# A change to a kernel

A Trainium2 kernel in Tile for eight cores. Each change is traced through the code before it is run; then its result is given, and at the end why.

## The inputs

From the reference program:

~~~python
D_MODEL = 1024
BATCH = 1
SEQ = 512
DEPTH = 2
N_ATT_HEADS = 8
HEAD_DIM = 64
ATT_W = N_ATT_HEADS * HEAD_DIM
N_IDX_HEADS = 4
IDX_DIM = HEAD_DIM
INDEX_TOPK_MAX = 256
Q_BLOCK = 128
D_SSM = D_MODEL
SSM_HEAD_DIM = 64
N_SSM_HEADS = D_SSM // SSM_HEAD_DIM
N_GROUPS = 2
D_STATE = 128
CONV_K = 4
CHUNK = 128
CONV_CH = D_SSM + 2 * N_GROUPS * D_STATE
ROPE_THETA = 10000.0
EPS = 1e-6
NEG = -1e30
IN_SIZES = (ATT_W, HEAD_DIM, HEAD_DIM, ATT_W,
            N_IDX_HEADS * IDX_DIM, IDX_DIM, N_IDX_HEADS,
            D_SSM, CONV_CH, N_SSM_HEADS,
            D_MODEL, D_MODEL)
N_IN = sum(IN_SIZES)
kernel_name = 'hybrid_dsa_ssd_gated_merge_adaln'
_drawn_inputs = setup_float32
def setup_float32(seed: int = 0) -> dict:
    key = jax.random.key(0)
    ks = jax.random.split(key, 16)
    f32 = jnp.float32
    x = jax.random.normal(ks[0], (BATCH, SEQ, D_MODEL), f32)
    c = jax.random.normal(ks[1], (BATCH, D_MODEL), f32)
    w_ada = jax.random.normal(ks[2], (DEPTH, D_MODEL, 3 * D_MODEL), f32) * (0.5 * D_MODEL ** -0.5)
    b_ada = jax.random.normal(ks[3], (DEPTH, 3 * D_MODEL), f32) * 0.02
    norm_g = 1.0 + 0.05 * jax.random.normal(ks[4], (DEPTH, D_MODEL), f32)
    w_in = jax.random.normal(ks[5], (DEPTH, D_MODEL, N_IN), f32) * D_MODEL ** -0.5
    conv_w = jax.random.normal(ks[6], (DEPTH, CONV_K, CONV_CH), f32) * CONV_K ** -0.5
    conv_b = jax.random.normal(ks[7], (DEPTH, CONV_CH), f32) * 0.02
    dt0 = jnp.exp(jax.random.uniform(ks[8], (DEPTH, N_SSM_HEADS), f32, math.log(1e-3), math.log(1e-1)))
    dt_bias = dt0 + jnp.log(-jnp.expm1(-dt0))
    a_log = jnp.log(jax.random.uniform(ks[9], (DEPTH, N_SSM_HEADS), f32, 1.0, 16.0))
    d_skip = 1.0 + 0.1 * jax.random.normal(ks[10], (DEPTH, N_SSM_HEADS), f32)
    ssm_norm_g = 1.0 + 0.05 * jax.random.normal(ks[11], (DEPTH, D_SSM), f32)
    w_branch_a = jax.random.normal(ks[12], (DEPTH, ATT_W, D_MODEL), f32) * ATT_W ** -0.5
    w_branch_s = jax.random.normal(ks[13], (DEPTH, D_SSM, D_MODEL), f32) * D_SSM ** -0.5
    w_out = jax.random.normal(ks[14], (DEPTH, D_MODEL, D_MODEL), f32) * D_MODEL ** -0.5
    final_g = 1.0 + 0.05 * jax.random.normal(ks[15], (D_MODEL,), f32)
    return {'x': x, 'c': c, 'w_ada': w_ada, 'b_ada': b_ada, 'norm_g': norm_g, 'w_in': w_in,
            'conv_w': conv_w, 'conv_b': conv_b, 'dt_bias': dt_bias, 'a_log': a_log, 'd_skip': d_skip,
            'ssm_norm_g': ssm_norm_g, 'w_branch_a': w_branch_a, 'w_branch_s': w_branch_s,
            'w_out': w_out, 'final_g': final_g}
def setup_float32(seed=0):
    import zlib
    import numpy as np
    out = dict(_drawn_inputs(seed))
    spreads = {}
    factors = {'b_ada': 2.943, 'norm_g': 3.164, 'conv_b': 8.0, 'd_skip': 3.542, 'ssm_norm_g': 4.864}
    for name, (base, spread) in spreads.items():
        noise = np.random.default_rng([zlib.crc32(name.encode()), seed]).standard_normal(out[name].shape)
        drawn = base * np.exp(spread * noise) if base else spread * noise
        out[name] = __import__('jax').numpy.asarray(drawn.astype(out[name].dtype))
    for name, factor in factors.items():
        out[name] = (out[name] * factor).astype(out[name].dtype)
    return out
def setup_inputs():
    return {k: jnp.asarray(v).astype(jnp.bfloat16) for k, v in setup_float32(0).items()}
~~~

## The kernel

This version passes the check below. Parts that the changes do not touch are left out, as marked.

~~~python
import numpy as np
import ml_dtypes
from concourse import mybir, bass
A = mybir.AluOpType
F = mybir.ActivationFunctionType
AX = mybir.AxisListType
BF = mybir.dt.bfloat16
F32 = mybir.dt.float32
F32R = mybir.dt.float32r
G8 = [list(range(8))]
def input_shard_spec():
    s = ("core_a", "core_b", "hbm")
    return {"x": (None, s, None), "w_ada": (None, None, s)}
def _tables():
    L, hd = 512, 64
    inv = 10000.0 ** (-np.arange(0, hd, 2, dtype=np.float32) / hd)
    ang = np.arange(L, dtype=np.float32)[:, None] * inv.astype(np.float32)[None, :]
    ang = np.concatenate([ang, ang], -1)
    cos, sin = np.cos(ang), np.sin(ang)
    sgn = np.concatenate([-np.ones(32), np.ones(32)]).astype(np.float32)
    rope = np.stack([cos, sin * sgn[None]], 1).astype(np.float32)
    ropeT = np.stack([cos.T, (sin * sgn[None]).T], 1)
# ... lines 23 to 31 left out
def kernel(tc, ins, outs):
    nc = tc.nc
    V, S, T, P, SY = nc.vector, nc.scalar, nc.tensor, nc.gpsimd, nc.sync
# ... lines 35 to 46 left out
    with ExitStack() as es:
# ... lines 48 to 50 left out
        pc = es.enter_context(tc.psum_pool(name="pc", bufs=4))
        pss = es.enter_context(tc.psum_pool(name="ps", bufs=4))
        es.enter_context(tc.manual_schedule(engines={mybir.EngineType.SP, mybir.EngineType.PE, mybir.EngineType.DVE, mybir.EngineType.Activation, mybir.EngineType.Pool}))
        def cps(name):
            return pc.tile([128, 512], F32, name=name, tag="c")
        def sps(name):
            return pss.tile([128, 512], F32, name=name, tag="s")
        def exchange(stream, *items):
            with tc.collective(replica_groups=G8, shared_outs=[d for d, *_ in items], sems=len(items), stream=stream) as cc:
                for i, (d, s_, kind, pat) in enumerate(items):
                    cc.remote_dma_broadcast_einops(d, s_, remote_sem=cc.sems[i], **{kind: pat})
                for i, (d, *_) in enumerate(items):
                    cc.wait_inc(cc.sems[i], 16, acquire=[d])
        AG = ("repeat", "R p f -> S p R f")
        A2A = ("rearrange", "R p (S f) -> S p R f")
        def load(dst, src, step):
            for k in range(0, dst.shape[1], step):
                SY.dma_start(out=dst[:, k:k + step], in_=src[:, k:k + step])
        def kp(src):
            return src.rearrange("(k p) n -> p k n", p=128)
        stg = cp.tile([72, 128], BF, name="stg")
        stb = cp.tile([48, 128], BF, name="stb")
        brow = cp.tile([1, 2, 3, 128], BF, name="brow")
        cst = cp.tile([128, 5, 128], BF, name="cst")
        warm = cp.tile([1, 8], F32, name="warm")
# ... lines 76 to 78 left out
        S.dma_start(out=cst[:, 0], in_=cst_d[:, 0, :])
        wada = [wp.tile([128, 8, 384], BF, name=f"wada{l}", tag="wo1", bufs=1) for l in range(2)]
        load(wada[0], kp(ins["w_ada"][0]), 4)
        xr = ap.tile([64, 1024], BF, name="xr", tag="fc", bufs=5)
        S.dma_start(out=xr[:], in_=ins["x"][0])
        identf_t = cp.tile([128, 128], F32, name="identf")
        S.dma_start(out=stg[8:24, :], in_=ins["norm_g"].rearrange("l (k p) -> (l k) p", p=128))
        S.dma_start(out=stg[24:72, :], in_=ins["b_ada"].rearrange("l (k p) -> (l k) p", p=128))
        S.dma_start(out=identf_t[:], in_=idf_d[:, :])
        S.dma_start(out=cst[:, 1:5], in_=cst_d[:, 1:5, :])
        grp = pid // 4
        offs = [pid * 128, 1024 + grp * 128, 1280 + grp * 128]
        hp = cp.tile([128, 3, 2, 2], BF, name="hp")
        rope = cp.tile([64, 2, 64], F32, name="rope")
        causal = cp.tile([128, 256], F32, name="causal")
        ropeT = cp.tile([64, 2, 512], F32, name="ropeT")
        W = [{}, {}]
        def load_loc(l, halves=(0, 1)):
            w = W[l]
            wl = kp(w_in[l])
            if 0 in halves:
                w["loc"] = wp.tile([128, 8, 468], BF, name="wloc", tag="wloc", bufs=1)
            for kh in halves:
                ks = slice(kh * 4, kh * 4 + 4)
                for c0, c1, o in ((0, 324, 1152), (324, 452, 512), (452, 468, 4036)):
                    SY.dma_start(out=w["loc"][:, ks, c0:c1], in_=wl[:, ks, o:o + c1 - c0])
        def load_bc(l):
            W[l]["bc"] = wp.tile([128, 8, 512], BF, name="wbc", tag="wbc", bufs=1)
            load(W[l]["bc"], kp(w_in[l])[:, :, 3524:4036], 4)
        def load_col(l, a, b):
            if a == 0:
                W[l]["col"] = wp.tile([128, 8, 640], BF, name="wcol", tag="wcol", bufs=1)
            for c0, o, n in [(0, 2500 + pid * 128, 128), (128, 1476 + pid * 128, 128), (256, pid * 64, 64), (320, 640 + pid * 64, 64),
                             (384, 4052 + pid * 128, 128), (512, 5076 + pid * 128, 128)][a:b]:
                load(W[l]["col"][:, :, c0:c0 + n], kp(w_in[l])[:, :, bass.ds(o, n)], 8 if l == 0 else 4)
        gscr = cp.tile([1, 8], F32, name="gscr")
        gscb = cp.tile([1, 8], BF, name="gscb")
        def gate_on(apx):
            SY.dma_start(out=gscr[0:1, 0:1] if apx.dtype == F32 else gscb[0:1, 0:2], in_=apx)
        def load_out(l, nm):
# ... lines 119 to 121 left out
            if nm == "o":
                ts = [ap.tile([128, 4, 1024], BF, name="wo0", tag="hall1"), wp.tile([128, 4, 1024], BF, name="wo1", tag="wo1", bufs=1)]
            else:
                ts = [wp.tile([128, nk, 1024], BF, name="w" + nm, tag="w" + nm, bufs=1)]
# ... lines 126 to 134 left out
        identf = identf_t[:]
        identb = cst[:, 0, :]
        u1b, t2b, negdup = cst[:, 1, :], cst[:, 2, :], cst[:, 3, :]
        onesf_t = cp.tile([128, 128], F32, name="onesf")
        P.memset(onesf_t[:], 1.0)
        onesf = onesf_t[:]
        maskz = cp.tile([128, 2, 256], BF, name="maskz")
        P.memset(maskz[:], 0.0)
        wz = maskz[:].rearrange("p a b -> p (a b)")
        zrow = cp.tile([1, 128], BF, name="zrow")
        V.memset(zrow[:], 0.0)
        onesb = cp.tile([1, 512], BF, name="onesb")
        V.memset(onesb[:], 1.0)
        def trans(dst_ps, src, ident):
            T.transpose(dst_ps, src, ident)
        pT = pc.tile([128, 128], BF, name="pT", tag="c")
        trans(pT[:, 0:8], stg[0:8, :], identb[0:8, 0:8])
        cT = cp.tile([128, 8], F32, name="cT")
        V.tensor_copy(cT[:], pT[:, 0:8])
        th = cp.tile([128, 8], F32, name="th")
        S.activation(th[:], cT[:], F.Tanh, scale=0.5)
        sc = cp.tile([128, 8], F32, name="sc")
        sqr = ap.tile([64, 1024], BF, name="sqr", tag="fc", bufs=5)
        ssq0 = cp.tile([64, 1], F32, name="ssq0")
# ... lines 159 to 161 left out
        schl = cp.tile([128, 8, 2], BF, name="schl")
        V.tensor_copy(schl[:, :, 0], sc[:])
        V.tensor_tensor(schl[:, :, 1], sc[:], schl[:, :, 0], A.subtract)
        xT_ps = pc.tile([128, 8, 64], BF, name="xT_ps", tag="c")
        for k in range(8):
            trans(xT_ps[:, k], xr[:, k * 128:(k + 1) * 128], identb[0:64, 0:64])
        xT = ap.tile([128, 8, 64], F32, name="xT", tag="xT", bufs=2)
        V.tensor_copy(xT[:], xT_ps[:])
        prB = cp.tile([128, 48], F32, name="prB")
        hpf = cp.tile([128, 3, 2, 2], F32, name="hpf")
        Dc = cp.tile([128, 2], F32, name="Dc")
        browh = cp.tile([1, 2, 3, 128], BF, name="browh")
        mhalf = cp.tile([128, 1], F32, name="mhalf")
        V.memset(mhalf[:], -0.5)
        def rs_bcast(ms_of, n, width, name):
            ms = ap.tile([64, width], F32, name=name + "ms", tag="ms")
            V.tensor_scalar(ms[:], ms_of, 1.0 / n, 1e-6, A.mult, A.add)
            rs = ap.tile([64, width], F32, name=name + "rs", tag="rs")
            P.tensor_tensor(rs[:], ms[:], mhalf[0:64, :].to_broadcast([64, width]), A.pow)
            return rs
        def bcast_rows(rs, width, name, mk=cps):
            rb = mk(name + "rb")
            for j in range(width):
                T.matmul(rb[:, j * 64:(j + 1) * 64], lhsT=rs[:, j:j + 1].to_broadcast([64, 128]), rhs=identf[0:64, 0:64], start=True, stop=True)
            return rb
        def warmup(n):
            wps = cps("wps")
            for _ in range(n):
                T.matmul(wps[:], lhsT=wz[:, 0:128], rhs=wz[:], start=True, stop=True)
        moda = []
        def small_loads():
            for i in range(3):
                SY.dma_start(out=stb[24 + i * 8:32 + i * 8, :], in_=conv_w.rearrange("l t c -> (l t) c")[:, bass.ds(offs[i], 128)])
                SY.dma_start(out=brow[0:1, :, i, :], in_=conv_b[:, bass.ds(offs[i], 128)].unsqueeze(0))
            for i, n in enumerate(("dt_bias", "a_log", "d_skip")):
                SY.dma_start(out=hp[:, i], in_=ins[n][:, bass.ds(pid * 2, 2)].unsqueeze(0).to_broadcast([128, 2, 2]))
            SY.dma_start(out=stb[0:16, :], in_=ins["ssm_norm_g"].rearrange("l (k p) -> (l k) p", p=128))
            SY.dma_start(out=stb[16:24, :], in_=ins["final_g"].rearrange("(k p) -> k p", p=128))
        def modulation(l):
            mps = pss.tile([128, 6], F32, name="mps", tag="s")
            for m in range(3):
                for k in range(8):
                    T.matmul(mps[:, m * 2:m * 2 + 2], lhsT=wada[l][:, k, m * 128:(m + 1) * 128], rhs=schl[:, k, :], start=(k == 0), stop=(k == 7))
            modl = cp.tile([128, 3], F32, name=f"modl{l}")
            V.tensor_reduce(modl[:], mps[:].rearrange("p (a b) -> p a b", b=2), axis=AX.X, op=A.add)
            if l == 0:
                gate_on(modl[0:1, 0:1])
            ma = cp.tile([128, 8, 3], F32, name=f"moda{l}")
            exchange("m", (ma[:], modl[:], *AG))
            moda.append(ma)
# ... lines 212 to 214 left out
        prT_ps = pc.tile([128, 72], BF, name="prT_ps", tag="c")
        trans(prT_ps[:], stg[:], identb[0:72, 0:72])
        prT = cp.tile([128, 72], F32, name="prT")
# ... lines 218 to 220 left out
        xh = ap.tile([128, 8, 64], F32, name="xh", tag="fc", bufs=5)
# ... lines 222 to 225 left out
        for hf in range(2):
# ... lines 227 to 229 left out
        mod = cp.tile([128, 2, 24], F32, name="mod")
        A1 = cp.tile([128, 2, 8], F32, name="A1")
        gate = cp.tile([128, 2, 8], F32, name="gate")
        def mod_finish(l):
            V.tensor_tensor(mod[:, l].rearrange("p (r m) -> p r m", m=3), moda[l][:],
                            prT[:, 24 + 24 * l:48 + 24 * l].rearrange("p (r m) -> p r m", m=3), A.add)
            V.scalar_tensor_tensor(A1[:, l], mod[:, l, 8:16], 1.0, prT[:, 8 + 8 * l:16 + 8 * l], A.add, A.mult)
            V.tensor_scalar(gate[:, l], mod[:, l, 16:24], 0.5, None, A.mult)
        def late_params():
            ps_ = pc.tile([128, 48], BF, name="prB_ps", tag="c")
            trans(ps_[:], stb[:], identb[0:48, 0:48])
            V.tensor_copy(hpf[:], hp[:])
            S.activation(hpf[:, 1], hpf[:, 1], F.Exp)
            V.tensor_copy(Dc[0:64, :], hpf[0:64, 2, :, 0])
            V.tensor_copy(Dc[64:128, :], hpf[64:128, 2, :, 1])
            V.tensor_scalar(browh[:], brow[:], 0.5, None, A.mult)
            V.tensor_scalar(hpf[:, 1], hpf[:, 1], -1.0, None, A.mult)
            prps.append(ps_)
        prps = []
        def late_params2():
            V.tensor_copy(prB[:, 0:24], prps[0][:, 0:24])
            V.tensor_scalar(prB[:, 24:48], prps[0][:, 24:48], 0.5, None, A.mult)
        def bc(apx):
            return apx.unsqueeze(2).to_broadcast([128, apx.shape[1], 64])
        def rowsum(dst, sq, ks):
            for k in ks:
                T.matmul(dst, lhsT=sq[:, k], rhs=onesf[:, 0:1] if sq.dtype == F32 else t2b[:, 127:128], start=(k == ks[0]), stop=(k == ks[-1]))
        def split_hl(src, dst):
            V.tensor_copy(dst[:, 0], src)
            V.tensor_tensor(dst[:, 1], src, dst[:, 0], A.subtract)
        def projT(ps_of, wt, cs, ks, rhs, np_, first=0, last=None):
            last = last or (lambda c, k: k == ks[-1])
            for c in cs:
                for k in ks:
                    T.matmul(ps_of(c), lhsT=wt(k, c * 128), rhs=rhs[:, 0:np_, k, :], start=(k == first), stop=last(c, k))
        dgs = {}
        def build_dg(l, i):
            dg = ap.tile([128, 4, 128], F32R if l == 0 else BF, name="dg", tag="dg", bufs=3)
            col = 24 + i * 8 + l * 4
            for t in range(4):
                if l == 0 and i != 2:
                    S.activation(dg[:, t], identf, F.Copy, scale=prB[:, col + t:col + t + 1])
                else:
                    P.tensor_scalar(dg[:, t], identf, prB[:, col + t:col + t + 1], None, A.mult)
            dgs[i] = dg
        xsum = [None]
        xdz = []
        TK = [[9, 4, 6, 1, 2, 1, 1, 1, 1], [3, 3, 7, 1, 3, 1, 1, 1, 1]]
        rs0 = None
        for l in range(2):
            hp_prec = l == 0
            AD = F32 if hp_prec else BF
            SD = F32R if hp_prec else BF
            npass = 2 if hp_prec else 1
            PW = 64 * npass
            w = W[l]
            h = ap.tile([128, 8, 64], F32, name="h", tag="fc", bufs=5)
            hl = ap.tile([128, 2, 8, 64], BF, name="hl", tag="hl")
            hli = ap.tile([128, 8, 2, 64], BF, name="hli", tag="fs", bufs=4)
# ... lines 289 to 295 left out
            else:
                rs1 = rs_bcast(xsum[0], 1024, 1, "n1")
                xh = ap.tile([128, 8, 64], F32, name="xh", tag="fc", bufs=5)
                V.tensor_tensor(xh[:], xT[:], bc(A1[:, l]), A.mult)
                warmup(3)
                rb = bcast_rows(rs1, 1, "n1")
                rbs = ap.tile([128, 64], F32, name="rbs", tag="rd")
                S.activation(rbs[:], rb[:, 0:64], F.Copy)
# ... lines 304 to 310 left out
            hall = [ap.tile([128, 8, 8, 64], BF, name=f"hall{i}", tag=f"hall{i}") for i in range(npass)]
# ... lines 312 to 315 left out
            xz = ap.tile([128, 4, 2, 128], SD, name="xdz", tag="xdz")
            P.memset(xz[:].bitcast(F32) if l == 0 else xz[:], 0.0)
            xdz.append(xz)
            if l == 1:
                warmup(7)
            loc = cps("loc")
            for k in range(8):
                T.matmul(loc[:, 0:468], lhsT=hli[:, k].rearrange("p i f -> p (i f)"), rhs=w["loc"][:, k], start=(k == 0), stop=(k == 7))
            bcp = sps("bcp")
            def bcproj(cs):
                projT(lambda c: bcp[:, c * PW:(c + 1) * PW], lambda k, c0: w["bc"][:, k, c0:c0 + 128], cs, range(8), hl, npass)
            ll = ap.tile([64, 468], F32, name="ll", tag="fs", bufs=4)
# ... lines 328 to 332 left out
            def rope_rows(dst, src, nh, tag):
                s3 = src.rearrange("p (h d) -> p h d", d=64)
                B = ap.tile([64, nh, 64], F32, name="ropeB", tag=tag)
                V.tensor_tensor(dst, s3, rope[:, 0:1, :].to_broadcast([64, nh, 64]), A.mult)
                V.tensor_tensor(B[:, :, 0:32], s3[:, :, 32:64], rope[:, 1:2, 0:32].to_broadcast([64, nh, 32]), A.mult)
                V.tensor_tensor(B[:, :, 32:64], s3[:, :, 0:32], rope[:, 1:2, 32:64].to_broadcast([64, nh, 32]), A.mult)
                V.tensor_tensor(dst, dst, B[:], A.add)
            qk = ap.tile([64, 6, 64], F32, name="qk", tag="qk")
# ... lines 341 to 347 left out
            trans(tp[:, 128:192], qk[:, 2:4].rearrange("p a b -> p (a b)"), identf[0:64, 0:64])
            def cmm(pp, i, ps):
                for k in range(8):
                    T.matmul(pp[:], lhsT=w["col"][:, k, i * 128:(i + 1) * 128], rhs=hall[ps][:, :, k, :], start=(k == 0 and ps == 0), stop=(k == 7 and ps == npass - 1))
            def cproj(i, pp):
                for ps in range(npass):
                    cmm(pp, i, ps)
                return pp
# ... lines 356 to 359 left out
            wi = ap.tile([128, 4], F32, name="wi", tag="wi")
            dtl = ap.tile([128, 16], F32, name="dtl", tag="dtl")
            kvs = ap.tile([128, 128], AD, name="kvs", tag="kvs")
# ... lines 363 to 369 left out
            kr = ap.tile([64, 2, 64], F32, name="kr", tag="kr")
            kiT = ap.tile([128, 64], F32, name="kiT", tag="kiT")
# ... lines 372 to 374 left out
            qiT = ap.tile([128, 2, 64], F32, name="qiT", tag="qiT")
            V.tensor_copy(qiT[:].rearrange("p a b -> p (a b)"), tp[:, 64:192])
            kia = ap.tile([128, 8, 64], F32, name="kia", tag="kia")
            dta = ap.tile([128, 8, 2], F32, name="dta", tag="dta")
# ... lines 379 to 386 left out
            kva = ap.tile([128, 8, 128], AD, name="kva", tag="kva")
# ... lines 388 to 390 left out
            bcl = ap.tile([128, 256], AD, name="bcl", tag="bcl")
            bca = ap.tile([128, 8, 256], AD, name="bca", tag="big")
# ... lines 393 to 401 left out
            def convin(i, src):
                xp = ap.tile([128, 515], SD, name=f"xp{i}", tag="xp", bufs=2)
                V.memset(xp[:, 0:3].bitcast(F32) if hp_prec else xp[:, 0:3], 0.0)
                S.activation(xp[:, 3:515] if i == 0 else xp[:, 3:515].rearrange("p (r f) -> p r f", f=64), src, F.Copy)
                return xp
            def conv(i, xp, odt):
                dg = dgs[i]
                cv = sps(f"cv{i}")
                for t in range(4):
                    T.matmul(cv[:], lhsT=dg[:, t], rhs=xp[:, t:t + 512], start=(t == 0), stop=False)
                T.matmul(cv[:], lhsT=browh[0:1, l, i], rhs=onesb[0:1, :], start=False, stop=True)
                tt = ap.tile([128, 512], F32, name="tt", tag="fs", bufs=4)
                S.activation(tt[:], cv[:], F.Tanh)
                o = ap.tile([128, 512], odt, name=f"cvo{i}", tag=f"cvo{i}")
                V.scalar_tensor_tensor(o[:], tt[:], 1.0, cv[:], A.add, A.mult)
                return o
# ... lines 418 to 428 left out
            for b in range(2):
                r = ap.tile([128, 2, 256], F32, name="relu", tag="relu", bufs=2)
# ... lines 431 to 437 left out
            for hh in (0, 2, 1, 3):
                ns = ap.tile([128, 256], F32, name="score", tag="score", bufs=2)
# ... lines 440 to 457 left out
            ml = ap.tile([128, 128], F32, name="ml", tag="ml")
            tk = [score, 0]
            def topk(n):
                for _ in range(n):
                    i = tk[1] // 2
                    if tk[1] >= 31:
                        return
                    if tk[1] % 2 == 0:
                        V.max(ml[:, i * 8:i * 8 + 8], tk[0][:])
                    else:
                        nx = ap.tile([128, 256], F32, name="work", tag="work", bufs=2)
                        V.match_replace(nx[:], ml[:, i * 8:i * 8 + 8], tk[0][:], -3e38)
                        tk[0] = nx
                    tk[1] += 1
            tks = iter(TK[l])
            def topseg():
                topk(next(tks))
            dx = ap.tile([128, 4, 2], F32, name="dx", tag="dx")
# ... lines 476 to 478 left out
            da = ap.tile([128, 4, 2], F32, name="da", tag="da")
# ... lines 480 to 482 left out
            dw = ap.tile([128, 4, 2], F32, name="dw", tag="dw")
            V.tensor_scalar(dw[:], da[:], 2.0, None, A.add)
            V.reciprocal(dw[:], dw[:])
            dy = ap.tile([128, 4, 2], F32, name="dy", tag="dy")
            V.scalar_tensor_tensor(dy[:], da[:], 2.0, dw[:], A.mult, A.mult)
            for _ in range(2):
                ey = ap.tile([128, 4, 2], F32, name="ey", tag="ey")
# ... lines 490 to 498 left out
            dt = ap.tile([128, 4, 2], F32, name="dt", tag="dt")
            V.scalar_tensor_tensor(dt[:], dx[:], 0.0, dy[:], A.max, A.add)
            adt = ap.tile([128, 4, 2], F32, name="adt", tag="adt")
            topk(1)
            V.tensor_tensor(adt[:], dt[:], hpf[:, 1, l].unsqueeze(1).to_broadcast([128, 4, 2]), A.mult)
            ahl = ap.tile([128, 2, 4, 2], BF, name="ahl", tag="ahl")
# ... lines 505 to 513 left out
            qs = ap.tile([128, 512], BF, name="qs", tag="qs")
            tga = ap.tile([64, 512], F32, name="tga", tag="fs", bufs=4)
            S.activation(tga[:], qp[64:128, :], F.Tanh, scale=0.5)
            gsr = ap.tile([64, 512], AD, name="gsr", tag="mr", bufs=4)
            V.scalar_tensor_tensor(gsr[:], tga[:], 1.0, qp[64:128, :], A.add, A.mult)
            rot = ap.tile([64, 512], F32, name="rot", tag="fs", bufs=4)
            for hf in range(2):
                S.activation(rot[hf * 32:hf * 32 + 32, :], qp[32 - hf * 32:64 - hf * 32, :], F.Copy)
            q1 = ap.tile([64, 512], F32, name="q1", tag="fs", bufs=4)
            S.activation(q1[:], qp[0:64, :], F.Copy)
            nacs = ap.tile([128, 4, 2], F32, name="nacs", tag="nacs")
            V.tensor_scalar(nacs[:].rearrange("p c h -> p (c h)"), nap[:, 0:8], -1.0, None, A.mult)
            cd = ap.tile([128, 4, 2], F32, name="cd", tag="cd")
# ... lines 527 to 530 left out
            qall = ap.tile([128, 8, 64], BF, name="qall", tag="qall")
            gar = ap.tile([64, 8, 64], AD, name="gar", tag="gar")
# ... lines 533 to 535 left out
            E = []
            for hh in range(2):
                sg = cps("sg")
                e = ap.tile([128, 4, 128], F32, name="E", tag="ex", bufs=4)
# ... lines 540 to 565 left out
            btp = pss.tile([128, 512], F32 if hp_prec else BF, name="btp", tag="s")
# ... lines 567 to 576 left out
            tt = ap.tile([128, 512], F32, name="tt", tag="fs", bufs=4)
            zc = ap.tile([128, 512], F32, name="zc", tag="fs", bufs=4)
            S.activation(tt[:], zp[:], F.Tanh, scale=0.5)
            S.activation(zc[:], zp[:], F.Copy)
            cbs = ap.tile([128, 512], F32, name="cbs", tag="fs", bufs=4)
            S.activation(cbs[:], cb[:], F.Copy)
            bk = ap.tile([128, 3, 128], BF, name="bk", tag="bk")
            S.activation(bk[:].rearrange("p c n -> p (c n)"), btp[:, 0:384], F.Copy)
            X = ap.tile([128, 512], F32, name="X", tag="ex", bufs=4)
            S.activation(X[:], ac[:], F.Exp)
            S.activation(tt[:], tt[:], F.Copy, bias=1.0)
            M = []
            for hh in range(2):
                m = ap.tile([128, 4, 128], SD, name="M", tag="mr", bufs=4)
# ... lines 591 to 593 left out
            sz = ap.tile([128, 512], F32, name="sz", tag="sz")
            P.tensor_tensor(sz[:], tt[:], zc[:], A.mult)
            xd2 = ap.tile([128, 4, 128], BF, name="xd2", tag="xd2")
# ... lines 597 to 600 left out
            for hh in range(2):
                xv = xdz[l][:, :, hh, hh * 64:hh * 64 + 64]
                V.tensor_tensor(xd2[:, :, hh * 64:hh * 64 + 64], xv, E[hh][:, :, 127:128].to_broadcast([128, 4, 64]), A.mult)
            topseg()
            stp = sps("stp")
            for c in range(3):
                T.matmul(stp[:, c * 128:c * 128 + 128], lhsT=bk[:, c], rhs=xd2[:, c], start=True, stop=True)
            yp = sps("yp")
            for c in range(4):
# ... lines 610 to 612 left out
            pv = None
            prev = []
            for c in range(3):
                pn = ap.tile([128, 128], SD, name="pv", tag="pv", bufs=3)
# ... lines 617 to 629 left out
            y1 = ap.tile([128, 512], F32, name="y1", tag="fs", bufs=4)
            V.scalar_tensor_tensor(y1[:], xs[:], Dc[:, l:l + 1], yp[:], A.mult, A.add)
            topseg()
            yx = ap.tile([128, 384], F32, name="yx", tag="fs", bufs=4)
# ... lines 634 to 637 left out
            y2 = ap.tile([128, 512], F32, name="y2", tag="y2")
            V.scalar_tensor_tensor(y2[:], y1[:], 0.5, sz[:], A.mult, A.mult)
            yg = ap.tile([128, 8, 64], F32, name="yg", tag="yg")
            exchange("y", (yg[:], y2[:], *A2A))
            topk(31)
            mlB = ap.tile([64, 128], F32, name="mlB", tag="mlB")
            V.tensor_copy(mlB[:], ml[64:128, ::-1])
            V.tensor_tensor(mlB[:], mlB[:], ml[0:64, :], A.max)
            Tm = ap.tile([64, 1], F32, name="Tm", tag="Tm")
            V.tensor_reduce(Tm[:], mlB[:], axis=AX.X, op=A.min)
            Td = ap.tile([128, 1], F32, name="Td", tag="Td")
# ... lines 649 to 652 left out
            glt = {}
            def glproj(i):
                gp = sps(f"gp{i}")
                cproj(3 + i, gp)
                glt[i] = (ap.tile([128, 512], AD, name=f"tg{i}", tag="mr", bufs=4), gp)
            def gltanh(i):
                S.activation(glt[i][0][:], glt[i][1][:], F.Tanh, scale=0.5)
            if l == 1:
                glproj(1)
                gltanh(1)
                glproj(0)
                gltanh(0)
            lgs = []
            for g in range(4):
                lg = cps(f"lg{g}")
                for i in range(npass):
                    T.matmul(lg[:], lhsT=qall[:, 2 * g:2 * g + 2, :].rearrange("p a b -> p (a b)"), rhs=kall[i], start=(i == 0), stop=False)
                lgs.append(lg)
            ysq = ap.tile([128, 8, 64], AD, name="ysq", tag="fs", bufs=4)
            def ysum():
                yss = sps("yss")
                S.activation(ysq[:], yg[:], F.Square)
                for g in range(2):
                    rowsum(yss[0:64, g:g + 1], ysq, range(g * 4, g * 4 + 4))
                return yss
            if l == 1:
                yss = ysum()
            else:
                glproj(1)
                gltanh(1)
            for g in range(4):
                T.matmul(lgs[g][:], lhsT=negdup, rhs=maskz[:].rearrange("p a b -> p (a b)"), start=False, stop=True)
            if l == 0:
                glproj(0)
            vv = ap.tile([128, 4, 64], AD, name="vv", tag="vv")
            sga = ap.tile([128, 4, 64], AD, name="sga", tag="sga")
# ... lines 689 to 691 left out
            yn = ap.tile([128, 8, 64], F32, name="yn", tag="fs", bufs=4)
            P.tensor_tensor(yn[:], yg[:], bc(prB[:, 8 * l:8 + 8 * l]), A.mult)
            pr, mxs, sms = [], [], []
            def softmax1(g):
                mx = ap.tile([128, 1], F32, name="mx", tag="mx", bufs=2)
                V.reduce_max(mx[:], lgs[g][:], axis=AX.X)
                V.tensor_scalar(mx[:], mx[:], -0.125, None, A.mult)
                p = ap.tile([128, 512], AD, name="p", tag="ex", bufs=4)
                sm = ap.tile([128, 1], F32, name="sm", tag="sm", bufs=2)
                S.activation(p[:], lgs[g][:], F.Exp, bias=mx[:], scale=0.125, accum_out=sm[:])
                pr.append(p)
                sms.append(sm)
            def softmax2(g):
                rc = ap.tile([128, 1], F32, name="rc", tag="rc", bufs=2)
                V.reciprocal(rc[:], sms[g][:])
                V.tensor_scalar(pr[g][:], pr[g][:], rc[:], None, A.mult)
            if l == 1:
                yrs = rs_bcast(yss[0:64, 0:2], 512, 2, f"y{l}")
            softmax1(0)
            softmax1(1)
            softmax2(0)
            softmax1(2)
            softmax2(1)
            softmax1(3)
            softmax2(2)
            softmax2(3)
            if l == 0:
                yss = ysum()
                yrs = rs_bcast(yss[0:64, 0:2], 512, 2, f"y{l}")
            gts = ap.tile([128, 2, 8, 64], AD, name="gts", tag="big")
            if l == 0:
                gltanh(0)
            exchange("g", (gts[:, 1], glt[1][0][:], *A2A))
            m2 = ap.tile([128, 512], F32, name="m2", tag="y2")
            def yspart(hf):
                ysp = sps("ysp")
                projT(lambda c: ysp[:, (c - hf * 4) * PW:(c - hf * 4 + 1) * PW], w["s"], range(hf * 4, hf * 4 + 4), range(8), ynhl, npass)
                pv4 = ysp[:, 0:4 * PW].rearrange("p (c i f) -> p c i f", i=npass, f=64)
                src = pv4[:, :, 0]
                if npass == 2:
                    t_ = ap.tile([128, 4, 64], F32, name="gtmp", tag="fs", bufs=4)
                    S.activation(t_[:], pv4[:, :, 0], F.Copy)
                    V.tensor_tensor(t_[:], t_[:], pv4[:, :, 1], A.add)
                    src = t_[:]
                V.scalar_tensor_tensor(m2[:, hf * 256:hf * 256 + 256].rearrange("p (c f) -> p c f", f=64), gts[:, 1, hf * 4:hf * 4 + 4], 1.0, src, A.add, A.mult)
            og = ap.tile([128, 4, 64], F32, name="og", tag="og")
            oghl = ap.tile([128, 2, 4, 64], BF, name="oghl", tag="oghl")
            op = pss.tile([64, 512], F32, name="op", tag="s")
            pts = []
            def ptrans(g):
                ptp = pc.tile([128, 512], AD, name="ptp", tag="c")
                for t in range(4):
                    trans(ptp[:, t * 128:(t + 1) * 128], pr[g][:, t * 128:(t + 1) * 128], idl)
                pt = ap.tile([128, 512], AD, name="pt", tag="mr", bufs=4)
                if g % 2:
                    V.tensor_copy(pt[:], ptp[:])
                else:
                    S.activation(pt[:], ptp[:], F.Copy)
                pts.append(pt)
            def pvmul(g):
                gl = slice(g * 128, g * 128 + 128)
                for t in range(4):
                    T.matmul(op[:, gl], lhsT=vv[:, t], rhs=pts[g][:, t * 128:(t + 1) * 128], start=(t == 0), stop=(t == 3))
            def ogate(gs):
                for e in range(2):
                    es_ = slice(e * 64, e * 64 + 64)
                    V.scalar_tensor_tensor(og[es_, gs], op[:].rearrange("p (g e f) -> p g e f", e=2, f=64)[:, gs, e], 0.5, sga[es_, gs], A.mult, A.mult)
                V.tensor_copy(oghl[:, 0, gs], og[:, gs])
                if npass == 2:
                    V.tensor_tensor(oghl[:, 1, gs], og[:, gs], oghl[:, 0, gs], A.subtract)
            ptrans(0)
            ptrans(1)
            yb = bcast_rows(yrs, 2, f"y{l}", sps)
            ybs = ap.tile([128, 128], F32, name="ybs", tag="work", bufs=2)
            S.activation(ybs[:], yb[:, 0:128], F.Copy)
            ynhl = ap.tile([128, 2, 8, 64], BF, name="ynhl", tag="ynhl")
            for g in range(2):
                gs = slice(g * 4, g * 4 + 4)
                P.tensor_tensor(yn[:, gs], yn[:, gs], ybs[:, g * 64:g * 64 + 64].unsqueeze(1).to_broadcast([128, 4, 64]), A.mult)
            for g in range(2):
                gs = slice(g * 4, g * 4 + 4)
                S.activation(ynhl[:, 0, gs], yn[:, gs], F.Copy)
                if npass == 2:
                    P.tensor_tensor(ynhl[:, 1, gs], yn[:, gs], ynhl[:, 0, gs], A.subtract)
            pvmul(0)
            ptrans(2)
            pvmul(1)
            if l == 1:
                yspart(0)
            ptrans(3)
            exchange("g", (gts[:, 0], glt[0][0][:], *A2A))
            ogate(slice(0, 2))
            pvmul(2)
            pvmul(3)
            ogate(slice(2, 4))
            if l == 0:
                modulation(1)
            if l == 0:
                yspart(0)
            yspart(1)
            if l == 0:
                load_loc(1)
# ... lines 794 to 800 left out
            mg = ap.tile([128, 8, 64], F32, name="mg", tag="fc", bufs=5)
            mghl = ap.tile([128, 2, 8, 64], BF, name="mghl", tag="mghl")
            xn = ap.tile([128, 8, 64], F32, name="xT", tag="xT", bufs=2)
            xsq = ap.tile([128, 8, 64], F32, name="xsq", tag="fc", bufs=5)
# ... lines 805 to 820 left out
            if l == 1:
                fps = []
                fh = ap.tile([128, 8, 64], F32, name="fh", tag="fc", bufs=5)
            def xoc(c):
                return xo[c // 4][:, (c % 4) * PW:(c % 4 + 1) * PW]
# ... lines 826 to 829 left out
            for hf in range(2):
                ks = slice(hf * 4, hf * 4 + 4)
                xo4 = xo[hf][:, 0:4 * PW].rearrange("p (c i f) -> p c i f", i=npass, f=64)
                src = xo4[:, :, 0]
                if npass == 2:
                    xt = ap.tile([128, 4, 64], F32, name="xt", tag="fs", bufs=4)
                    S.activation(xt[:], xo4[:, :, 0], F.Copy)
                    V.tensor_tensor(xt[:], xt[:], xo4[:, :, 1], A.add)
                    src = xt[:]
                xu = ap.tile([128, 4, 64], F32, name="xu", tag="fs", bufs=4)
                V.tensor_tensor(xu[:], src, bc(gate[:, l, ks]), A.mult)
                (V if hf else P).tensor_tensor(xn[:, ks], xu[:], xT[:, ks], A.add)
                S.activation(xsq[:, ks], xn[:, ks], F.Square)
                if l == 1:
                    V.tensor_tensor(fh[:, ks], xn[:, ks], bc(prB[:, 16 + hf * 4:20 + hf * 4]), A.mult)
                    fp = cps("fp")
                    for k in range(4):
                        trans(fp[0:64, k * 128:(k + 1) * 128], fh[:, hf * 4 + k], identf)
                    fps.append(fp)
            xT = xn
            rowsum(xs2[0:64, 0:1], xsq, range(8))
            xsum[0] = xs2[0:64, 0:1]
        rsf = rs_bcast(xsum[0], 1024, 1, "fin")
        for half in range(2):
            cols = slice(half * 512, half * 512 + 512)
            orow = ap.tile([64, 512], BF, name="orow", tag="relu", bufs=2)
# ... lines 856 to 859 left out
            oall = ap.tile([64, 8, 512], BF, name="oall", tag=f"hall{half}")
# ... lines 861 to 863 left out
~~~

## The check

Each version is built for the chip and then run in the instruction-level simulator with its race detector on. The run must end, and the outputs must be finite and agree with the reference within bounds. A version can fail by a data race, a semaphore race, a deadlock, NaN or inf, wrong values, a read of memory that it has not written, or a refusal by the build. The simulator fills memory that was never written with NaN and refuses most reads of bytes that still belong to an earlier tile. Tile gives a tile its slot at its first write; tiles of one tag take their slots in the order in which the code first writes them, while other ready work may be reordered; a deadlock over slots is found when the kernel is built. The race detector takes semaphore waits and drains, with what follows from them, as order. Queue order serves between TensorE's matmuls and transposes, except in the row-tile case below; on another engine it does not order a compute instruction's write after an earlier compute instruction's read, whatever the distance. It also counts as data races, when nothing orders them, two engines on one PSUM bank and 32-partition quadrant, reads included; two matmuls from different row tiles of one tiling mode into one bank and quadrant; and two Pool instructions in which different Q7 cores both read or both write the same 16 partitions, the cores being counted from each operand's start partition. A wait on an engine's compute instruction covers its earlier compute instructions. Most reads of SBUF or PSUM bytes last written under another tensor's name are refused, padding included.

## Change 1, to the kernel above

~~~diff
--- before.py
+++ after.py
@@ -297,7 +297,7 @@
                 rs1 = rs_bcast(xsum[0], 1024, 1, "n1")
                 xh = ap.tile([128, 8, 64], F32, name="xh", tag="fc", bufs=5)
                 V.tensor_tensor(xh[:], xT[:], bc(A1[:, l]), A.mult)
-                warmup(3)
+                warmup(1)
                 rb = bcast_rows(rs1, 1, "n1")
                 rbs = ap.tile([128, 64], F32, name="rbs", tag="rd")
                 S.activation(rbs[:], rb[:, 0:64], F.Copy)
@@ -317,7 +317,7 @@
             P.memset(xz[:].bitcast(F32) if l == 0 else xz[:], 0.0)
             xdz.append(xz)
             if l == 1:
-                warmup(7)
+                warmup(6)
             loc = cps("loc")
             for k in range(8):
                 T.matmul(loc[:, 0:468], lhsT=hli[:, k].rearrange("p i f -> p (i f)"), rhs=w["loc"][:, k], start=(k == 0), stop=(k == 7))
@@ -602,6 +602,21 @@
                 xv = xdz[l][:, :, hh, hh * 64:hh * 64 + 64]
                 V.tensor_tensor(xd2[:, :, hh * 64:hh * 64 + 64], xv, E[hh][:, :, 127:128].to_broadcast([128, 4, 64]), A.mult)
             topseg()
+            lgs = []
+            def lgqk(g):
+                lg = cps(f"lg{g}")
+                for i in range(npass):
+                    T.matmul(lg[:], lhsT=qall[:, 2 * g:2 * g + 2, :].rearrange("p a b -> p (a b)"), rhs=kall[i], start=(i == 0), stop=False)
+                lgs.append(lg)
+            glt = {}
+            def glproj(i, passes):
+                if i not in glt:
+                    glt[i] = (ap.tile([128, 512], AD, name=f"tg{i}", tag="mr", bufs=4), sps(f"gp{i}"))
+                for ps in passes:
+                    cmm(glt[i][1], 3 + i, ps)
+            def gltanh(i):
+                S.activation(glt[i][0][:], glt[i][1][:], F.Tanh, scale=0.5)
+            lgqk(0)
             stp = sps("stp")
             for c in range(3):
                 T.matmul(stp[:, c * 128:c * 128 + 128], lhsT=bk[:, c], rhs=xd2[:, c], start=True, stop=True)
@@ -610,6 +625,12 @@
                 sl = slice(c * 128, c * 128 + 128)
                 for hh in range(2):
                     T.matmul(yp[:, sl], lhsT=xdz[l][:, c, hh], rhs=M[hh][:, c], start=(hh == 0), stop=(hh == 1))
+            lgqk(1)
+            lgqk(2)
+            lgqk(3)
+            if l == 1:
+                glproj(1, range(npass))
+                gltanh(1)
             pv = None
             prev = []
             for c in range(3):
@@ -639,6 +660,13 @@
             V.scalar_tensor_tensor(y2[:], y1[:], 0.5, sz[:], A.mult, A.mult)
             yg = ap.tile([128, 8, 64], F32, name="yg", tag="yg")
             exchange("y", (yg[:], y2[:], *A2A))
+            if l == 0:
+                modulation(1)
+                glproj(1, (0,))
+            else:
+                glproj(0, range(npass))
+                gltanh(0)
+                warmup(6)
             topk(31)
             mlB = ap.tile([64, 128], F32, name="mlB", tag="mlB")
             V.tensor_copy(mlB[:], ml[64:128, ::-1])
@@ -650,48 +678,26 @@
                 V.tensor_scalar(Td[hf * 64:hf * 64 + 64], Tm[:], -1e29, None, A.max)
             for hf in range(2):
                 V.tensor_scalar(maskz[hf * 64:hf * 64 + 64, hf], score[hf * 64:hf * 64 + 64], Td[hf * 64:hf * 64 + 64], None, A.is_lt)
-            glt = {}
-            def glproj(i):
-                gp = sps(f"gp{i}")
-                cproj(3 + i, gp)
-                glt[i] = (ap.tile([128, 512], AD, name=f"tg{i}", tag="mr", bufs=4), gp)
-            def gltanh(i):
-                S.activation(glt[i][0][:], glt[i][1][:], F.Tanh, scale=0.5)
-            if l == 1:
-                glproj(1)
-                gltanh(1)
-                glproj(0)
-                gltanh(0)
-            lgs = []
-            for g in range(4):
-                lg = cps(f"lg{g}")
-                for i in range(npass):
-                    T.matmul(lg[:], lhsT=qall[:, 2 * g:2 * g + 2, :].rearrange("p a b -> p (a b)"), rhs=kall[i], start=(i == 0), stop=False)
-                lgs.append(lg)
-            ysq = ap.tile([128, 8, 64], AD, name="ysq", tag="fs", bufs=4)
-            def ysum():
-                yss = sps("yss")
-                S.activation(ysq[:], yg[:], F.Square)
-                for g in range(2):
-                    rowsum(yss[0:64, g:g + 1], ysq, range(g * 4, g * 4 + 4))
-                return yss
-            if l == 1:
-                yss = ysum()
-            else:
-                glproj(1)
-                gltanh(1)
             for g in range(4):
                 T.matmul(lgs[g][:], lhsT=negdup, rhs=maskz[:].rearrange("p a b -> p (a b)"), start=False, stop=True)
             if l == 0:
-                glproj(0)
+                glproj(1, (1,))
+            gts = ap.tile([128, 2, 8, 64], AD, name="gts", tag="big")
             vv = ap.tile([128, 4, 64], AD, name="vv", tag="vv")
             sga = ap.tile([128, 4, 64], AD, name="sga", tag="sga")
             for hf in range(2):
                 P.tensor_copy(vv[hf * 64:hf * 64 + 64], va[hf * 64:hf * 64 + 64].rearrange("p (t e) f -> p t e f", e=2)[:, :, hf])
                 P.tensor_copy(sga[hf * 64:hf * 64 + 64], gar[:].rearrange("p (k e) f -> p k e f", e=2)[:, :, hf])
+            if l == 1:
+                exchange("g", (gts[:, 1], glt[1][0][:], *A2A), (gts[:, 0], glt[0][0][:], *A2A))
             yn = ap.tile([128, 8, 64], F32, name="yn", tag="fs", bufs=4)
             P.tensor_tensor(yn[:], yg[:], bc(prB[:, 8 * l:8 + 8 * l]), A.mult)
-            pr, mxs, sms = [], [], []
+            ysq = ap.tile([128, 8, 64], AD, name="ysq", tag="fs", bufs=4)
+            S.activation(ysq[:], yg[:], F.Square)
+            yss = sps("yss")
+            for g in range(2):
+                rowsum(yss[0:64, g:g + 1], ysq, range(g * 4, g * 4 + 4))
+            pr, sms = [], []
             def softmax1(g):
                 mx = ap.tile([128, 1], F32, name="mx", tag="mx", bufs=2)
                 V.reduce_max(mx[:], lgs[g][:], axis=AX.X)
@@ -705,23 +711,6 @@
                 rc = ap.tile([128, 1], F32, name="rc", tag="rc", bufs=2)
                 V.reciprocal(rc[:], sms[g][:])
                 V.tensor_scalar(pr[g][:], pr[g][:], rc[:], None, A.mult)
-            if l == 1:
-                yrs = rs_bcast(yss[0:64, 0:2], 512, 2, f"y{l}")
-            softmax1(0)
-            softmax1(1)
-            softmax2(0)
-            softmax1(2)
-            softmax2(1)
-            softmax1(3)
-            softmax2(2)
-            softmax2(3)
-            if l == 0:
-                yss = ysum()
-                yrs = rs_bcast(yss[0:64, 0:2], 512, 2, f"y{l}")
-            gts = ap.tile([128, 2, 8, 64], AD, name="gts", tag="big")
-            if l == 0:
-                gltanh(0)
-            exchange("g", (gts[:, 1], glt[1][0][:], *A2A))
             m2 = ap.tile([128, 512], F32, name="m2", tag="y2")
             def yspart(hf):
                 ysp = sps("ysp")
@@ -736,17 +725,18 @@
                 V.scalar_tensor_tensor(m2[:, hf * 256:hf * 256 + 256].rearrange("p (c f) -> p c f", f=64), gts[:, 1, hf * 4:hf * 4 + 4], 1.0, src, A.add, A.mult)
             og = ap.tile([128, 4, 64], F32, name="og", tag="og")
             oghl = ap.tile([128, 2, 4, 64], BF, name="oghl", tag="oghl")
-            op = pss.tile([64, 512], F32, name="op", tag="s")
-            pts = []
+            pts, ptps = [], []
             def ptrans(g):
                 ptp = pc.tile([128, 512], AD, name="ptp", tag="c")
                 for t in range(4):
                     trans(ptp[:, t * 128:(t + 1) * 128], pr[g][:, t * 128:(t + 1) * 128], idl)
+                ptps.append(ptp)
+            def ptcopy(g):
                 pt = ap.tile([128, 512], AD, name="pt", tag="mr", bufs=4)
                 if g % 2:
-                    V.tensor_copy(pt[:], ptp[:])
+                    V.tensor_copy(pt[:], ptps[g][:])
                 else:
-                    S.activation(pt[:], ptp[:], F.Copy)
+                    S.activation(pt[:], ptps[g][:], F.Copy)
                 pts.append(pt)
             def pvmul(g):
                 gl = slice(g * 128, g * 128 + 128)
@@ -759,35 +749,54 @@
                 V.tensor_copy(oghl[:, 0, gs], og[:, gs])
                 if npass == 2:
                     V.tensor_tensor(oghl[:, 1, gs], og[:, gs], oghl[:, 0, gs], A.subtract)
+            ynhl = ap.tile([128, 2, 8, 64], BF, name="ynhl", tag="ynhl")
+            def ynorm():
+                yb = bcast_rows(yrs, 2, f"y{l}", sps)
+                ybs = ap.tile([128, 128], F32, name="ybs", tag="work", bufs=2)
+                S.activation(ybs[:], yb[:, 0:128], F.Copy)
+                for g in range(2):
+                    gs = slice(g * 4, g * 4 + 4)
+                    P.tensor_tensor(yn[:, gs], yn[:, gs], ybs[:, g * 64:g * 64 + 64].unsqueeze(1).to_broadcast([128, 4, 64]), A.mult)
+            def ysplit():
+                for g in range(2):
+                    gs = slice(g * 4, g * 4 + 4)
+                    S.activation(ynhl[:, 0, gs], yn[:, gs], F.Copy)
+                    if npass == 2:
+                        P.tensor_tensor(ynhl[:, 1, gs], yn[:, gs], ynhl[:, 0, gs], A.subtract)
+            softmax1(0)
+            softmax1(1)
+            softmax2(0)
+            yrs = rs_bcast(yss[0:64, 0:2], 512, 2, f"y{l}")
+            if l == 0:
+                gltanh(1)
+                exchange("g", (gts[:, 1], glt[1][0][:], *A2A))
             ptrans(0)
+            softmax1(2)
+            softmax2(1)
+            ynorm()
             ptrans(1)
-            yb = bcast_rows(yrs, 2, f"y{l}", sps)
-            ybs = ap.tile([128, 128], F32, name="ybs", tag="work", bufs=2)
-            S.activation(ybs[:], yb[:, 0:128], F.Copy)
-            ynhl = ap.tile([128, 2, 8, 64], BF, name="ynhl", tag="ynhl")
-            for g in range(2):
-                gs = slice(g * 4, g * 4 + 4)
-                P.tensor_tensor(yn[:, gs], yn[:, gs], ybs[:, g * 64:g * 64 + 64].unsqueeze(1).to_broadcast([128, 4, 64]), A.mult)
-            for g in range(2):
-                gs = slice(g * 4, g * 4 + 4)
-                S.activation(ynhl[:, 0, gs], yn[:, gs], F.Copy)
-                if npass == 2:
-                    P.tensor_tensor(ynhl[:, 1, gs], yn[:, gs], ynhl[:, 0, gs], A.subtract)
+            ptcopy(0)
+            softmax1(3)
+            ysplit()
+            softmax2(2)
+            ptcopy(1)
+            softmax2(3)
+            if l == 0:
+                glproj(0, range(npass))
+                gltanh(0)
+                exchange("g", (gts[:, 0], glt[0][0][:], *A2A))
+            op = pss.tile([64, 512], F32, name="op", tag="s")
             pvmul(0)
             ptrans(2)
+            ptcopy(2)
             pvmul(1)
-            if l == 1:
-                yspart(0)
+            ogate(slice(0, 2))
             ptrans(3)
-            exchange("g", (gts[:, 0], glt[0][0][:], *A2A))
-            ogate(slice(0, 2))
+            ptcopy(3)
+            yspart(0)
             pvmul(2)
             pvmul(3)
             ogate(slice(2, 4))
-            if l == 0:
-                modulation(1)
-            if l == 0:
-                yspart(0)
             yspart(1)
             if l == 0:
                 load_loc(1)
@@ -827,13 +836,18 @@
                 projT(xoc, w["o"], range(8), range(hf * 4, hf * 4 + 4), mghl, npass, -1, lambda c, k: k == 7 and c % 4 == 3)
             if l == 0:
                 mod_finish(1)
+            xts = []
+            if npass == 2:
+                for hf in range(2):
+                    xt = ap.tile([128, 4, 64], F32, name="xt", tag="fs", bufs=4)
+                    S.activation(xt[:], xo[hf][:, 0:4 * PW].rearrange("p (c i f) -> p c i f", i=npass, f=64)[:, :, 0], F.Copy)
+                    xts.append(xt)
             for hf in range(2):
                 ks = slice(hf * 4, hf * 4 + 4)
                 xo4 = xo[hf][:, 0:4 * PW].rearrange("p (c i f) -> p c i f", i=npass, f=64)
                 src = xo4[:, :, 0]
                 if npass == 2:
-                    xt = ap.tile([128, 4, 64], F32, name="xt", tag="fs", bufs=4)
-                    S.activation(xt[:], xo4[:, :, 0], F.Copy)
+                    xt = xts[hf]
                     V.tensor_tensor(xt[:], xt[:], xo4[:, :, 1], A.add)
                     src = xt[:]
                 xu = ap.tile([128, 4, 64], F32, name="xu", tag="fs", bufs=4)
@@ -842,12 +856,14 @@
                 S.activation(xsq[:, ks], xn[:, ks], F.Square)
                 if l == 1:
                     V.tensor_tensor(fh[:, ks], xn[:, ks], bc(prB[:, 16 + hf * 4:20 + hf * 4]), A.mult)
-                    fp = cps("fp")
+                    fps.append(cps("fp"))
+                    if hf:
+                        rowsum(xs2[0:64, 0:1], xsq, range(8))
                     for k in range(4):
-                        trans(fp[0:64, k * 128:(k + 1) * 128], fh[:, hf * 4 + k], identf)
-                    fps.append(fp)
+                        trans(fps[hf][0:64, k * 128:(k + 1) * 128], fh[:, hf * 4 + k], identf)
             xT = xn
-            rowsum(xs2[0:64, 0:1], xsq, range(8))
+            if l == 0:
+                rowsum(xs2[0:64, 0:1], xsq, range(8))
             xsum[0] = xs2[0:64, 0:1]
         rsf = rs_bcast(xsum[0], 1024, 1, "fin")
         for half in range(2):
~~~

### Trace

1. Hunks in order.
 (a) `warmup(3)` becomes `warmup(1)`: fewer matmuls into a `wps` tile, pool `pc`, tag "c".
 (b) `warmup(7)` becomes `warmup(6)`: the same.
 (c) After `xd2`: `lgqk`, `glproj(i, passes)` and `gltanh` are defined, and `lgqk(0)` writes `lg0`, tag "c".
 (d) After `yp`: `lgqk(1)` to `lgqk(3)` write `lg1` to `lg3`, tag "c"; in layer 1 also `gp1` (tag "s") and `tg1` (tag "mr").
 (e) After `exchange("y", ...)`: layer 0 gets `modulation(1)` (`mps`, tag "s") and half of `gp1`; layer 1 gets `gp0`, `tg0` and `warmup(6)` (tag "c").
 (f) The old logits and gate blocks go; `gts` (tag "big") is declared earlier; layer 1 sends both gates in one exchange with two semaphores; `ysq`/`yss` are unified.
 (g) Softmax, `yrs`, `ptrans`/`ptcopy`, `ynorm`/`ysplit`, `op` and `yspart` are reordered.
 (h) The two `xt` copies (tag "fs") move ahead of their loop.
 (i) The `xs2` rowsum in layer 1 moves before the last transposes.

2. Hunks (a) and (b): does the loop count alter any operand? `warmup(n)` makes one `wps = cps("wps")` and runs n matmuls with `start=True, stop=True` on `wz`, whose bytes come from `maskz`. `P.memset(maskz[:], 0.0)` wrote them first. With n = 1 or 6 the tile is still written, and nobody reads it. These two close.

3. Hunk (c), operands. `lgqk` reads `qall` and `kall[i]`. `qall` is declared well above, and `kall` is bound in lines left out; the old read came later in the same layer. Tile draws the read-after-write wait from whichever write traced earlier. Each `lg` is [128, 512] F32, 2 KiB, one bank. The group begins with `start=(i == 0)`, and `stop=False` leaves it open until the `negdup` matmul with `stop=True`. Four groups in four separate banks do not clear each other's bits: the Trainium skill's PSUM page puts the clearing at one bank times the quadrants written. Operands and flags hold.

4. How long do the `lg` banks stay taken? `pc` is `tc.psum_pool(name="pc", bufs=4)`, and `cps` always uses `tag="c"`, so there are four slots. The last accesses of `lg0` are `T.matmul(lgs[g][:], lhsT=negdup, ...)`, then `V.reduce_max(mx[:], lgs[g][:], ...)` and the Exp activation in `softmax1(0)`. The others follow the same path. So from `lgqk(3)` until `softmax1(0)` has read `lg0`, all four "c" slots are occupied: lg0, lg1, lg2, lg3.

5. Which new code takes a "c" tile in that span? In layer 0 hunk (e) runs `modulation(1)`, whose `mps` is `pss.tile(..., tag="s")`, and `glproj(1, (0,))`, whose `gp1` is `sps`, again tag "s". Neither needs a "c" slot. Lines 617 to 629 and 634 to 637 are left out, and whether they call `cps` is not to be guessed. On the printed lines layer 0 has no fifth "c" tile here.

6. Layer 1 runs the else branch: `glproj(0, range(npass))`, `gltanh(0)`, `warmup(6)`. `gp0` is tag "s". `warmup(6)` runs `wps = cps("wps")`, which is tag "c", and its first matmul is the first write, the moment at which the tile needs a slot. Slots: lg0, lg1, lg2, lg3 live, zero free. `wps` therefore waits for the oldest, `lg0`, to be released.

7. Can `lg0` be released without `wps` going first? Release needs `softmax1(0)`, which needs the `negdup` matmul on `lgs[0]`. That matmul stands later in the code, on the same TensorE, after the six `wps` matmuls. The line `tc.manual_schedule(engines={... EngineType.PE, EngineType.DVE, ...})` puts PE under a manual order, so the queue keeps the written order: `wps`, then `negdup`. `wps` waits for the release of `lg0`; `lg0` waits for `negdup`; `negdup` stands behind `wps`. This is a cycle.

8. Is there an escape? Could `wps` share a slot with an `lg`? A slot holds one live tile, and `lg0` is still to be accumulated into and read. Could the old placement show a fifth slot? In the version before, the layer 1 warmups stood ahead of the logits, when no `lg` was live, so it never held four `lg` tiles beside a `wps`. Could `warmup` be rebound to another pool? The only printed definition uses `cps`, and the diff leaves it alone. The cycle stands and does not depend on timing.

9. Hunk (f), briefly. `gts` is first written by the exchange, not at its declaration, so the earlier `ap.tile` line takes nothing. `exchange` sizes `sems=len(items)`, 2 in layer 1, and each item waits on its own `cc.sems[i]` for 16. `tg1` and `tg0` are written by `gltanh` before the exchange reads them. Closed.

10. Hunk (g), tag "mr", 4 slots, layer 0 first writes: tg1, pt0, pt1, tg0, pt2, pt3. pt2 needs a slot released; the first "g" exchange reads tg1 earlier. pt3 needs another slot released, such as that of pt0, by `pvmul(0)`, issued before `ptcopy(3)`. Tag "c": `ptp0` needs `lg0` read by `softmax1(0)`, already issued; `ptp1` needs `softmax1(1)`; `ptp2` and `ptp3` need softmax 2 and 3, issued earlier. No further cycle.

11. Tag "s" in layer 0: `gp1` is held from its first half to `gltanh(1)`, `yss` to `rs_bcast`; `yb`, `gp0`, `op` and `ysp` follow. `op` first writes at `pvmul(0)`, after `gltanh(0)` read `gp0`. At most four are live. The two halves of `gp1` use `start` only at `ps == 0` and `stop` only at `ps == 1`, so the split accumulates correctly.

12. Hunks (h) and (i). The two `xt` tiles and two `xu` tiles make four "fs" tiles against `bufs=4`, each read inside its trip. The layer 1 rowsum at `hf == 1` follows both `xsq` writes in code. Both close.

13. Weighing: one fault is found, certain on every schedule: layer 1's `warmup(6)` asks for a fifth "c" bank while `lg0` to `lg3` hold all four, and the matmuls that would free them stand behind it on TensorE. Slot cycles are found at build, before any value is computed. The forecast is a deadlock, reported at the build.

Verdict before the run: it deadlocks (chance of passing: 3 in 100).

### Result

The version deadlocked.

~~~text
concourse.bass_interp.DeadlockException: Deadlock detected!
Tile wps_1896 (needed by I-1897, InstMatmult from kernel.py::190) is waiting for a slot of tag 'c' of pool 'pc' (bufs=4); all of that tag's slots are held by lg0_1819, lg1_1834, lg2_1836, lg3_1838.
If the tiles on a line above must be live at the same time, raise bufs= for their tag or give some of them another tag.
Core 0, ins I-1898, InstMatmult from kernel.py::190 deadlocked waiting for instruction I-1897, InstMatmult from kernel.py::190 to start in instruction I-1898
Core 0, ins I-1899, InstMatmult from kernel.py::190 deadlocked waiting for instruction I-1898, InstMatmult from kernel.py::190 to start in instruction I-1899
Core 0, ins I-1911, InstTensorScalarPtr from kernel.py::680 deadlocked waiting for instruction I-1901, InstMatmult from kernel.py::190 to complete in instruction I-1911
Core 0, ins I-1911, InstTensorScalarPtr from kernel.py::680 deadlocked waiting for instruction I-1898, InstMatmult from kernel.py::190 to complete in instruction I-1911
Core 0, ins I-1911, InstTensorScalarPtr from kernel.py::680 deadlocked waiting for i
~~~

## Trying a fix

Steps 6 and 7 found it: wps_1896, first written by I-1897, wants a "c" slot while lg0_1819, lg1_1834, lg2_1836, lg3_1838 hold all four. The layer 1 warmup(6) after gltanh(0) needs another pool; tag "s" serves, since gp0's reader is already issued.

~~~diff
--- before.py
+++ after.py
@@ -185,6 +185,6 @@
                 T.matmul(rb[:, j * 64:(j + 1) * 64], lhsT=rs[:, j:j + 1].to_broadcast([64, 128]), rhs=identf[0:64, 0:64], start=True, stop=True)
             return rb
-        def warmup(n):
-            wps = cps("wps")
+        def warmup(n, mk=cps):
+            wps = mk("wps")
             for _ in range(n):
                 T.matmul(wps[:], lhsT=wz[:, 0:128], rhs=wz[:], start=True, stop=True)
@@ -667,5 +667,5 @@
                 glproj(0, range(npass))
                 gltanh(0)
-                warmup(6)
+                warmup(6, sps)
             topk(31)
             mlB = ap.tile([64, 128], F32, name="mlB", tag="mlB")
~~~

The six matmuls no longer ask for a fifth "c" slot, so negdup and softmax1 can free the logits. In "s", stp, yp, gp1 and gp0, among others, come before wps; the printed readers are issued before it, and those of stp likely are, in left-out lines. wps has no reader, so yss and yb follow. The other warmups keep "c", with no logits live. What remains is a second fault behind the build deadlock, likely in the reordered exchanges. Chance of passing: 80 in 100.

The patched version passed the check.

The patched version passes, so the slot deadlock is cured and no second fault shows; it was not run on a chip. All six matmuls stay and the change is kept whole, at the price of one more claim on tag "s". They still read `maskz`, so its layer 1 `is_lt` writes wait for them. Hunks (h) and (i) were not run alone, so neither is proven alone.

## Why change 1 failed

The rule is that a tile cannot be first written until a slot of its tag is free; a slot that can be freed only by work that is itself ordered behind that write never comes. The message names the waiting tile and the four holders; here the queue order of TensorE closes the cycle. In the passing kernel the layer 1 warmups ran ahead of the logits, when no `lg` tile was live, and the logits were opened only after `topk(31)`, with no warmup between them and the `negdup` matmuls.

On a chip. The build stops while the instructions are being ordered, so no program exists and nothing reaches a chip.

The trace in hindsight. Steps 6 and 7 decided it, and both hold.

Step 7 omits a second link: `wz` is `maskz`, so the `is_lt` write before `negdup` also waits for the warmup's reads. The patched version keeps that link and passes, so alone it closes no cycle.

Step 5 left open whether unseen lines claim a "c" slot. The patched version passes with those lines unchanged, so if they claim one it does no harm. That pass also bears out, for the check, the finding of steps 10 to 12 that no further slot cycle exists.

To carry over. When tiles are first written earlier, or held longer, count the slots of their tag up to their last reader, and check every helper called in between, warm-up matmuls included, for a hidden claim on that tag.
